# A change to a kernel

A Trainium2 kernel in Tile. Each change is traced through the code before it is run; then its result is given, and at the end why.

## The inputs

From the reference program:

~~~python
D_MODEL = 1024
BATCH = 1
SEQ = 256
DEPTH = 1
N_ATTN_HEADS = 8
HEAD_DIM = 64
ATTN_WIDTH = N_ATTN_HEADS * HEAD_DIM
N_RG_BLOCKS = 8
RG_WIDTH = 512
RG_BLOCK = RG_WIDTH // N_RG_BLOCKS
MIX_WIDTH = ATTN_WIDTH + RG_WIDTH
IN_COLS = 3 * ATTN_WIDTH + 2 * RG_WIDTH
DILATED_PATTERNS = ((128, 1), (512, 4), (2048, 16))
BAND_BLOCK = 64
ROPE_THETA = 10000.0
CONV_WIDTH = 4
CONV_PAD_LEFT = 2
CONV_PAD_RIGHT = 1
RG_C = 8.0
N_MEM = 256
N_CROSS_HEADS = 4
CROSS_HEAD_DIM = 128
CROSS_WIDTH = N_CROSS_HEADS * CROSS_HEAD_DIM
D_FF = 4 * D_MODEL
NORM_EPS = 1e-6
NEG_BIG = -1e30
DEPTH_2 = 2
N_BRANCH = 4
BRANCH_WIDTH = 256
MLA_HEADS = 4
MLA_Q_LORA = 384
MLA_KV_LORA = 128
MLA_NOPE = 64
MLA_ROPE = 32
MLA_V = 64
FNET_GROUPS = 4
FNET_GROUP_DIM = 64
DIFF_HEADS = 4
DIFF_HEAD_DIM = 32
HGRN_HEADS = 4
HGRN_KEY_DIM = 64
HGRN_VAL_DIM = 64
HGRN_CHUNK = 64
D_FF_2 = -(-8 * D_MODEL // (3 * 256)) * 256
Q_BLOCK = 128
EPS = 1e-6
IN_TOTAL = sum(IN_WIDTHS)
_drawn_inputs = setup_inputs
def setup_inputs(seed=0):
    out = dict(first_inputs(seed))
    for name, value in second_inputs(seed + 1).items():
        if name != "x":
            out[name + "_2"] = value
    return out
def setup_inputs(seed=0):
    import zlib
    import numpy as np
    out = dict(_drawn_inputs(seed))
    spreads = {}
    factors = {'rg_a_b': 8.0,
     'rg_x_b': 8.0,
     'norm_cross_g': 8.0,
     'norm_mem_g': 4.862,
     'mla_g_qa_2': 8.0,
     'mla_g_kva_2': 8.0,
     'mla_g_qn_2': 8.0,
     'mla_g_kn_2': 8.0,
     'diff_g_qn_2': 8.0,
     'diff_g_kn_2': 8.0,
     'diff_lk2_2': 3.487,
     'diff_g_sub_2': 8.0,
     'hgrn_g_on_2': 7.758,
     'ln_ffn_2': 3.156}
    for name, (base, spread) in spreads.items():
        noise = np.random.default_rng([zlib.crc32(name.encode()), seed]).standard_normal(out[name].shape)
        drawn = base * np.exp(spread * noise) if base else spread * noise
        out[name] = jnp.asarray(drawn.astype(out[name].dtype))
    for name, factor in factors.items():
        out[name] = (out[name] * factor).astype(out[name].dtype)
    return out
~~~

## The kernel

This version passes the check below. Parts that the changes do not touch are left out, as marked.

~~~python
import math
from contextlib import ExitStack
import numpy as np
import concourse.bass as bass
import concourse.tile as tile
from concourse import mybir
F32 = mybir.dt.float32
F32R = mybir.dt.float32r
BF16 = mybir.dt.bfloat16
I32 = mybir.dt.int32
U8 = mybir.dt.uint8
AF = mybir.ActivationFunctionType
OP = mybir.AluOpType
AX = mybir.AxisListType.X
PSUM = bass.MemoryType.PSUM
T = 256
D = 1024
KD = D // 128
EPS = 1e-6
FF2 = 2816
TB = 8
LAYERS = 2
BRANCHES = (1, 0, 2, 3)
OUT_ORDER = (4, 5, 6, 7, 0, 1, 2, 3)
NL, NX = 3, 4
NW = 5
SB = 8
WARM = 36
G4, H2 = 16, 12
A0, A1 = 2, 4
X0, X1 = 1, 3
D0, D1 = 2, 4
M0, M1 = 1, 2
HA, HR, HM, HN = 200, 100, 100, 400
OFF = {}
_o = 0
for _n, _w in (("c_q", 384), ("c_kv", 128), ("k_rope", 32), ("fnet", 256), ("dq", 256), ("dk", 256),
               ("dv", 256), ("hq", 256), ("hi", 256), ("hff", 256), ("hfb", 256), ("hg", 256),
               ("gate", 4096)):
    OFF[_n] = (_o, _w)
    _o += _w
def _cols(name):
    o, w = OFF[name]
    return np.arange(o, o + w)
def _forget_cols():
    f, b = _cols("hff").reshape(4, 64), _cols("hfb").reshape(4, 64)
    return np.stack([f, b], 1).reshape(-1)
def _krope_cols():
    o, _ = OFF["k_rope"]
    t1, t2 = np.arange(o, o + 16), np.arange(o + 16, o + 32)
    return np.concatenate([t2, t1, t2, t1, t1, t2, t1, t2])
def plan():
    p = []
    r = np.arange
    def f(key, idx, cols, order=None):
        p.append((key, idx, cols, "F" if order is None else order))
    def t(key, idx, cols):
        p.append((key, idx, cols, "T"))
    t("w_in", (0,), 1536 + r(512))
    f("w_in", (0,), r(512))
    f("w_in", (0,), 512 + r(512))
    t("w_in", (0,), 1024 + r(512))
    f("w_in", (0,), 2048 + r(512))
    f("w_ck", (0,), r(512))
    f("w_out", (0,), r(1024), OUT_ORDER)
    f("w_cq", (0,), r(512))
    t("w_cv", (0,), r(512))
    f("w_co", (0,), r(1024))
    f("w_mlp_in", (0,), r(4096))
    f("w_mlp_out", (0,), r(1024))
    for l in range(LAYERS):
        f("w_in_2", (l,), _forget_cols())
        t("w_in_2", (l,), _cols("fnet"))
        for n in ("hq", "hg", "dq", "dk", "c_kv"):
            f("w_in_2", (l,), _cols(n))
        f("w_in_2", (l,), _krope_cols())
        f("w_in_2", (l,), _cols("c_q"))
        t("w_in_2", (l,), np.concatenate([_cols("hi"), _cols("dv")]))
        for n in BRANCHES:
            w = 1024 if n != BRANCHES[-1] else 256
            for o in range(0, 1024, w):
                f("w_in_2", (l,), _cols("gate")[n * 1024 + o:n * 1024 + o + w])
                f("w_branch_2", (l, n), o + r(w))
        f("w_out_2", (l,), r(1024))
        f("w_gate_up_2", (l,), np.concatenate(
            [np.concatenate([j * 128 + r(128), FF2 + j * 128 + r(128)]) for j in range(FF2 // 128)]))
        f("w_down_2", (l,), r(1024))
    return p
def stream_array(inp):
    tiles = []
    for key, idx, cols, kind in plan():
        w = np.asarray(inp[key])[idx][:, cols]
        k, n = w.shape
        w = w.reshape(k // 128, 128, n)
        if not isinstance(kind, str):
            w, kind = w[list(kind)], "F"
        if kind == "F":
            w = w.reshape(k // 128, 128, n // 128, 128).transpose(2, 0, 1, 3).reshape(-1, 128, 128)
        else:
            w = w.reshape(k // 128, 128, n // 128, 128).transpose(0, 2, 1, 3).reshape(-1, 128, 128)
        tiles.append(w)
    a = np.concatenate(tiles, axis=0)
    assert a.shape[0] % TB == 0, a.shape
    return np.ascontiguousarray(a.reshape(-1, TB, 128, 128).transpose(0, 2, 1, 3)).reshape(-1, 128, TB * 128)
class Cols:
    def __init__(self):
        self.at, self.parts, self.n = {}, [], 0
    def add(self, name, a):
        a = np.ascontiguousarray(a, dtype=np.float32).reshape(128, -1)
        self.at[name] = (self.n, a.shape[1])
        self.parts.append(a)
        self.n += a.shape[1]
    def array(self):
        return np.concatenate(self.parts, axis=1)
def fm(v):
    v = np.asarray(v)
    return np.moveaxis(v.reshape((v.shape[0] // 128, 128) + v.shape[1:]), 0, 1)
def rep(v, n):
    return np.tile(np.asarray(v), n)
def mla_rows(odd):
    plain = np.arange(64)
    a, b = 64 + np.arange(16), 80 + np.arange(16)
    return np.concatenate([a, b, b, a, plain] if odd else [plain, a, b, b, a])
def params(inp):
    c = Cols()
    for n in ("norm_mix_g", "norm_mem_g", "norm_cross_g", "norm_mlp_g"):
        c.add(n, fm(inp[n][0]))
    c.add("norm_final_g", fm(inp["norm_final_g"]))
    f32 = np.float32
    c.add("invf", np.tile((f32(10000.0) ** (-np.arange(32, dtype=f32) / f32(32))).astype(f32), 4))
    c.add("conv_w", fm(np.asarray(inp["conv_w"])[0].T))
    c.add("conv_b", fm(inp["conv_b"][0]))
    for n in ("rg_a_b", "rg_x_b", "rg_lambda"):
        c.add(n, fm(np.asarray(inp[n])[0].reshape(2, 512).T).transpose(0, 2, 1))
    for l in range(LAYERS):
        c.add(f"ln_mix{l}", fm(inp["ln_mix_2"][l]))
        c.add(f"ln_ffn{l}", fm(inp["ln_ffn_2"][l]))
        c.add(f"g_qa{l}", fm(inp["mla_g_qa_2"][l]))
        c.add(f"g_kva{l}", fm(inp["mla_g_kva_2"][l]))
        g = np.asarray(inp["mla_g_qn_2"][l])
        g = np.stack([g[mla_rows(0)], g[mla_rows(1)]], 1)
        c.add(f"mqg{l}", g)
        g = np.asarray(inp["mla_g_kn_2"][l])
        c.add(f"mkn{l}", np.concatenate([g[:64], g[:64]]))
        c.add(f"mkr{l}", np.concatenate([rep(np.concatenate([g[80:96], g[64:80]]), 2), rep(g[64:96], 2)]))
        for n, a in (("dgq", "diff_g_qn_2"), ("dgk", "diff_g_kn_2")):
# ... lines 147 to 154 left out
def small_weights(inp, l):
    uq = np.asarray(inp["mla_w_uq_2"][l])
    cols = np.concatenate([h * 96 + mla_rows(h % 2) for h in range(4)])
    uq = uq[:, cols].reshape(3, 128, 512).transpose(1, 0, 2).reshape(128, 1536)
    ukv = np.asarray(inp["mla_w_ukv_2"][l])
    kn = np.concatenate([h * 128 + np.arange(64) for h in range(4)])
    return np.concatenate([uq, ukv[:, kn], ukv[:, kn + 64]], axis=1)
def gate_blocks(inp):
    a = [np.asarray(inp[n])[0].reshape(2, 4, 2, 64, 64) for n in ("rg_a_w", "rg_x_w")]
    a = np.stack(a, 0)
    return np.ascontiguousarray(a.transpose(3, 4, 0, 1, 2, 5)).reshape(2, 64, 16, 64)
def constants():
# ... lines 167 to 169 left out
    c.add("sgn", np.tile(np.repeat([-1.0, 1.0], 32), 2))
    c.add("ssum", np.tile(np.eye(64), (2, 2)))
# ... lines 172 to 210 left out
def masks():
    s = np.arange(128)
    m = np.zeros((128, 7, 128))
    for li in range(7):
        b = 1 << li
        m[:, li] = (s[:, None] // (2 * b) == s[None] // (2 * b)) & (s[:, None] // b != s[None] // b)
    return m.reshape(128, 7 * 128).astype(np.uint8)
def bc(ap, shape):
    return ap.to_broadcast(shape)
class Kern:
    def __init__(self, ctx, tc, a, pcols, ccols, depth=5, ahead=2):
# ... lines 222 to 225 left out
        pool = lambda n, b, **k: ctx.enter_context(tc.tile_pool(name=n, bufs=b, **k))
# ... lines 227 to 248 left out
    def g4(self, name, dt=F32, shape=None):
        return self.gp.tile(shape or [128, 4, T], dt, name=name, tag="g4", bufs=G4)
    def small(self, name, n, dt=F32):
        return self.sp.tile([128, 16], dt, name=name, tag="small", bufs=24)[:, :n]
    def ps(self, name):
        return self.px.tile([128, 512], F32, name=name, tag="px")
    def pso(self, name):
        return self.po.tile([128, 512], F32, name=name, tag="po")
    def psl(self, name):
        return self.pl.tile([128, 512], F32, name=name, tag="pl")
    def C(self, name):
        o, n = self.cc.at[name]
        return self.ct[:, o:o + n]
    def G(self, name):
        o, n = self.pc.at[name]
        return self.pt[:, o:o + n]
    def _dma(self):
        if self.nd >= self.nblk:
            return
        w = self.wp.tile([128, TB * 128], F32, name="w", tag="w", bufs=NW)
# ... lines 269 to 278 left out
    def _split(self):
# ... lines 280 to 286 left out
        hi = self.wp.tile([128, SB * 128], F32R, name="whi", tag="whi", bufs=4)[:, :size * 128]
        lo = self.wp.tile([128, SB * 128], F32R, name="wlo", tag="wlo", bufs=4)[:, :size * 128]
# ... lines 289 to 292 left out
    def wtile(self, n=1):
        t0, size = self.parts[self.pi]
        while self.ns < min(self.pi + 1 + self.ahead, len(self.parts)):
            self._split()
        o = self.ti - t0
        assert o + n <= size
        hi, lo = self.blk_split[self.pi]
        self.ti += n
        if o + n == size:
            self.blk_split.pop(self.pi)
            self.pi += 1
        return hi[:, o * 128:(o + n) * 128], lo[:, o * 128:(o + n) * 128]
    def segment(self, key, idx, ncols, kind):
        assert self.plan[self.seg] == (key, idx, ncols, kind), (self.plan[self.seg], key, idx, ncols, kind)
        self.seg += 1
    def mm3(self, out, wh, wl, xh, xl, first, last, shared=False):
        mm = self.nc.tensor.matmul
        mm(out, wh, xh, start=first, stop=False, skip_group_check=shared)
        mm(out, wh, xl, start=False, stop=False, skip_group_check=shared)
        mm(out, wl, xh, start=False, stop=last, skip_group_check=shared)
    def split(self, hi, lo, src, scale=1.0):
        nc = self.nc
        nc.scalar.activation(hi, src, AF.Copy, scale=scale)
        if isinstance(scale, float) and scale == 1.0:
            nc.vector.tensor_tensor(lo, src, hi.bitcast(F32), op=OP.subtract)
        else:
            nc.vector.scalar_tensor_tensor(lo, src, scale, hi.bitcast(F32), op0=OP.mult, op1=OP.subtract)
    def rpow(self, name, src, n, mul, add):
        v = self.small("v", n)
        self.nc.vector.tensor_scalar(v, src, mul, add, op0=OP.mult, op1=OP.add)
        r = self.small(name, n)
        self.last_pow = self.nc.gpsimd.tensor_tensor(r, v, self.mhalf[:, :n], op=OP.pow)
        return r
    def bcast(self, r, cols, name):
        out = self.ps(name).rearrange("p (c t) -> p c t", t=T)
        for i, s in enumerate(cols):
            for h in range(2):
                x = r[:, h, s]
                n = x.shape[1]
                if n == 1:
                    src = x.to_broadcast([128, 128])
                else:
                    src = self.sp.tile([128, n, 128 // n], F32, name="rep", tag="rep", bufs=4)
                    self.nc.vector.tensor_copy(src, x.rearrange("p (n o) -> p n o", o=1)
                                               .to_broadcast([128, n, 128 // n]))
                    src = src.rearrange("p n o -> p (n o)")
                self.nc.tensor.transpose(out[:, i, h * 128:h * 128 + 128], src, self.C("ident"))
        return out
    def token_sums(self, ps, squares):
        for h in range(2):
            for i, (s, e) in enumerate(squares):
                self.nc.tensor.matmul(ps[:, h], s[:, h * 128:h * 128 + 128], e,
                                      start=(i == 0), stop=(i == len(squares) - 1))
class Norm:
    def __init__(self, K, n=KD, eng=None):
        self.K, self.n, self.k, self.filled = K, n, 0, 0
        self.eng = eng or K.nc.vector
        self.acc = None
    def square(self, src, scale=None):
        K = self.K
        n = src.shape[1]
        o = self.filled % 2
        if o == 0:
            self.sq = K.h2("sq")
        assert o + n <= 2
        if scale is None:
            K.nc.scalar.activation(self.sq[:, o:o + n], src, AF.Square)
        else:
            for c in range(n):
                K.nc.scalar.activation(self.sq[:, o + c], src[:, c], AF.Square, scale=scale[:, c:c + 1])
        self.filled += n
        if self.filled % 2 == 0:
            sq = self.sq
            K.defer(lambda: self.add(sq))
    def add(self, sq):
        K = self.K
        self.k += 2
        if self.acc is None:
            self.acc = sq
        else:
            self.eng.tensor_tensor(self.acc, self.acc, sq, op=OP.add)
        if self.k == self.n:
            a = self.acc
            self.eng.tensor_tensor(a[:, 0], a[:, 0], a[:, 1], op=OP.add)
    def sums(self):
        K = self.K
        assert self.k == self.n
        st = K.ps("ss")[:, :2]
        K.token_sums(st.rearrange("p (h n) -> p h n", h=2), [(self.acc[:, 0], K.C("ones")[:, :1])])
        return st
    def spread(self, r, name):
        K = self.K
        p = K.bcast(r.rearrange("p (h n) -> p h n", h=2), [slice(0, 1)], name + "p")
        b = K.sp.tile([128, T], F32, name=name + "b", tag="rb", bufs=3)
        K.nc.scalar.activation(b, p[:, 0, :], AF.Copy)
        return b
def run(gen):
    for _ in gen:
        pass
def interleave(filler, gens):
    gens = list(gens)
    fill = iter(filler)
    more = True
    while more or gens:
        if more:
            more = next(fill, StopIteration) is not StopIteration
        gens = [g for g in gens if next(g, StopIteration) is not StopIteration]
def advance(gens):
    return [g for g in gens if next(g, StopIteration) is not StopIteration]
def urgent(tc, gen, offset):
    while True:
        with tc.high_priority(offset):
            if next(gen, StopIteration) is StopIteration:
                return
        yield
class Body(Kern):
    def h2(self, name, dt=F32):
        return self.gp.tile([128, 2, T], dt, name=name, tag="h2", bufs=H2)
    def own(self, name, shape=None):
        return self.gp.tile(shape or [128, 2, T], F32, name=name, tag=name, bufs=1)
    def defer(self, f, n=1):
        while len(self.deferred) <= n:
            self.deferred.append([])
        self.deferred[n].append(f)
    def tick(self):
        if self.deferred:
            for f in self.deferred.pop(0):
                f()
    def boundary(self):
        self.tick()
        self.flush()
    def flush(self):
        p, self.pend = self.pend, []
        for f, a in p:
            f(*a)
    def lin(self, key, idx, M, act, consume, K=KD, fine=False, half=False, m0=0):
        self.segment(key, idx, M * 128, "F")
        for m in range(0, M, 2):
            n = min(2, M - m)
            ps = self.psl("pl").rearrange("p (c t) -> p c t", c=2)
            one = fine and m + 2 >= M
            for c in range(n):
                for k in range(K):
                    wh, wl = self.wtile()
                    xh, xl = act(k)
                    self.mm3(ps[:, c, :], wh, wl, xh, xl, k == 0, k == K - 1)
                self.tick()
                if c == n - 1 or one:
                    self.flush()
                if one:
                    consume(m0 + m + c, ps[:, c:c + 1], 1)
                if half and c < n - 1:
                    yield
            if n == 1:
                self.tick()
            if not one:
                self.pend.append((consume, (m0 + m, ps[:, :n], n)))
            yield
    def lin_w(self, key, idx, M, act, consume, K=KD, fine=False):
        self.segment(key, idx, M * 128, "F")
        mm = self.nc.tensor.matmul
        for m in range(0, M, 2):
            ps = self.pw.tile([128, 2, 2, T], F32, name="pw", tag="pw")
            one = fine and m + 2 >= M
            for c in range(2):
                for k in range(K):
                    wh, wl = self.wtile()
                    x = act(k)
                    mm(ps[:, c], wh, x, start=k == 0, stop=False, skip_group_check=True)
                    mm(ps[:, c, 0], wl, x[:, 0], start=False, stop=k == K - 1, skip_group_check=True)
                self.tick()
                if c == 1 or one:
                    self.flush()
                if one:
                    consume(m + c, ps[:, c:c + 1], 1)
            if not one:
                self.pend.append((consume, (m, ps, 2)))
            yield
    def joined(self, ps, n, name):
        t = self.h2(name)[:, :n]
        self.nc.scalar.activation(t, ps[:, :, 1], AF.Copy)
        self.nc.vector.tensor_tensor(t, ps[:, :, 0], t, op=OP.add)
        return t
    def lin_k(self, key, idx, M, act, consume, K=KD):
        self.segment(key, idx, M * 128, "T")
        ps = [self.ps("plk").rearrange("p (c t) -> p c t", c=2) for _ in range(M // 2)]
        for k in range(K):
            wh, wl = self.wtile(M)
            xh, xl = act(k)
            for c in range(M):
                s = slice(c * 128, c * 128 + 128)
                self.mm3(ps[c // 2][:, c % 2], wh[:, s], wl[:, s], xh, xl, k == 0 and c % 2 == 0, k == K - 1, True)
            if k >= K - 2:
                self.tick()
        for c in range(0, M, 2):
            self.pend.append((consume, (c, ps[c // 2], 2)))
        yield
    def lin_t(self, key, idx, ncols, act, consume, K=KD, steps=2):
        self.segment(key, idx, ncols, "T")
        ps = [self.psl("pl") for _ in range(2)]
        mm = self.nc.tensor.matmul
        for k in range(K):
            wh, wl = self.wtile(ncols // 128)
            xh, xl = act(k)
            for h in range(2):
                o = ps[h][:, :ncols]
                s = slice(h * 128, h * 128 + 128)
                mm(o, xh[:, s], wh, start=(k == 0), stop=False)
                mm(o, xh[:, s], wl, start=False, stop=False)
                mm(o, xl[:, s], wh, start=False, stop=(k == K - 1))
            if k % 2:
                self.boundary()
                if k < K - 1 and (k + 1) % (K // steps) == 0:
                    yield
        for h in range(2):
            consume(h, ps[h][:, :ncols])
        yield
    def drive(self, items):
        active = []
        for it in items:
            what, g = it if isinstance(it, tuple) else ("run", it)
            if what in ("start", "begin"):
                if what == "start":
                    self.flush()
                active.append(g)
            elif what == "need":
                self.flush()
                run(g)
            else:
                for _ in (g() if what == "lin" else g):
                    active = advance(active)
    def softmax(self, ps, scale, bias=None, normalize=True):
        nc = self.nc
        number = isinstance(scale, float)
        mx = self.small("mx", 2)
        src = ps
        if bias is not None:
            src = self.h2("sb")
            for q in range(2):
                nc.vector.tensor_tensor_reduce(src[:, q], ps[:, q], bias[:, q], 1.0, -3.0e38,
                                               OP.add, OP.max, mx[:, q:q + 1])
        else:
            nc.vector.tensor_reduce(mx, ps, AX, OP.max)
        nm = self.small("nm", 2)
        if number:
            nc.vector.tensor_scalar(nm, mx, -scale, None, op0=OP.mult)
        else:
            nc.vector.scalar_tensor_tensor(nm, mx, -1.0, scale, op0=OP.mult, op1=OP.mult)
        p = self.h2("p")
        den = self.small("den", 2)
        for q in range(2):
            nc.scalar.activation(p[:, q], src[:, q], AF.Exp, bias=nm[:, q:q + 1],
                                 scale=scale if number else scale[:, q:q + 1], accum_out=den[:, q:q + 1])
        rd = self.small("rd", 2)
        nc.vector.reciprocal(rd, den)
        if normalize:
            for q in range(2):
                nc.vector.tensor_scalar(p[:, q], p[:, q], rd[:, q:q + 1], None, op0=OP.mult)
        return p, rd
    def times(self, p, r):
        for q in range(2):
            self.nc.scalar.activation(p[:, q], p[:, q], AF.Copy, scale=r[:, q:q + 1])
    def transpose_p(self, p):
        pt = self.ps("ptp").rearrange("p (k t) -> p k t", k=2)
        for k in range(2):
            for q in range(2):
                self.nc.tensor.transpose(pt[:, k, q * 128:q * 128 + 128], p[:, q, k * 128:k * 128 + 128],
                                         self.C("ident"))
        s = self.h2("pts")
        self.nc.scalar.activation(s, pt, AF.Copy)
        return s
    def swap(self, src, n):
        s = self.h2("sw")
        for b in range(0, 128, n):
            o = b ^ n
            self.nc.sync.dma_start(s[o:o + n], src[b:b + n])
        return s
    def square(self, src, name="sq"):
        s = self.h2(name)
        self.nc.scalar.activation(s, src, AF.Square)
        return s
    def setup(self):
        nc, a, cst = self.nc, self.a, self.cst
        self.h = cst.tile([128, KD, T], F32, name="h")
        self.misc = cst.tile([128, 512], F32, name="misc")
        self.pt = cst.tile([128, a["P"].shape[1]], F32, name="pt")
        self.ct = cst.tile([128, a["C"].shape[1]], F32, name="ct")
        self.xx = cst.tile([128, KD, 2, T], F32R, name="xx")
        self.xh, self.xl = self.xx[:, :, 0], self.xx[:, :, 1]
        z = cst.tile([128, 128], BF16, name="warm")
# ... lines 583 to 598 left out
    def setup_late(self):
        nc, a, cst = self.nc, self.a, self.cst
        self.gb = [self.g4(f"gb{i}", shape=[128, 8, 128]) for i in range(2)]
        for i in range(2):
            nc.gpsimd.memset(self.gb[i], 0.0)
            for s in range(2):
                nc.sync.dma_start(self.gb[i][64 * s:64 * s + 64, :, 64 * s:64 * s + 64],
                                    a["gw"][s, :, 8 * i:8 * i + 8])
    def load_mem(self):
        self.mem = [self.g4(f"mem{i}") for i in range(2)]
        for i in range(2):
            self.nc.sync.dma_start(self.mem[i], self.a["memT"][:, 4 * i:4 * i + 4])
    def derived(self):
# ... lines 612 to 616 left out
        nc.vector.tensor_tensor(ab, t, lam, op=OP.max)
        one = self.misc[:, 16:24]
        nc.gpsimd.memset(one, math.e)
        nab = self.small("l2", 8)
        nc.vector.tensor_scalar(nab, ab, -1.0, None, op0=OP.mult)
        u = self.small("l3", 8)
        nc.gpsimd.tensor_tensor(u, one, nab, op=OP.pow)
        d = self.small("l4", 8)
        nc.vector.tensor_scalar(d, u, 2.0, None, op0=OP.add)
# ... lines 626 to 652 left out
    def rope_tables(self):
# ... lines 654 to 657 left out
        def new():
            n[0] += 1
            return buf[(n[0] - 1) // 16][:, (n[0] - 1) % 16]
        def ts(x, s1, s2, o0, o1):
            y = new()
            g.tensor_scalar(y, x, s1, s2, op0=o0, op1=o1)
            return y
        def tt(x, y, op):
            z = new()
            g.tensor_tensor(z, x, y, op=op)
            return z
        MAGIC = 12582912.0
        def rnd(x, s):
            return ts(ts(x, s, MAGIC, OP.mult, OP.add), -MAGIC, 1.0, OP.add, OP.mult)
        def mul(x, s):
            return ts(x, s, 0.0, OP.mult, OP.add)
        C = (6.283203125, -1.7818063497543335e-05, 2.430837753308879e-10)
# ... lines 675 to 684 left out
        def turns(k, parts):
            w = mul(k, parts[0])
            w = tt(w, rnd(w, 1.0), OP.subtract)
            w = tt(w, mul(k, parts[1]), OP.add)
            return tt(w, mul(k, parts[2]), OP.add)
# ... lines 690 to 707 left out
        self.rope = cst.tile([128, 2, T], F32, name="rope")
    def rope_spread(self):
# ... lines 710 to 713 left out
        sel = self.gp.tile([128, 4, 128], F32, name="sel", tag="h2", bufs=H2)
# ... lines 715 to 723 left out
    def prep(self, src, k0, norm, g, xh, xl, n):
        for k in range(k0, k0 + n):
            self.split(xh[:, k], xl[:, k], src[:, k], scale=g[:, k:k + 1])
        norm.square(src[:, k0:k0 + n])
    def act(self, xh, xl):
        return lambda k: (xh[:, k], xl[:, k])
    def norm_later(self, norm, name, at=2, width=D):
        out = {}
        def first():
            out["r"] = self.rpow(name + "r", norm.sums(), 2, 1.0 / width, EPS)
        def second():
            out["b"] = norm.spread(out["r"], name)
        def ahead(f):
            with self.tc.high_priority(HN):
                f()
        self.defer(lambda: ahead(first), at)
        self.defer(lambda: ahead(second), at + 1)
        return out
    def bT(self, b, c=2):
        return b.rearrange("p (o t) -> p o t", o=1).to_broadcast([128, c, T])
    def block1(self):
        nc = self.nc
        V = nc.vector
# ... lines 747 to 749 left out
        for j in range(8):
            self.prep(h, j, n1, self.G("norm_mix_g"), self.xh, self.xl, 1)
        r1 = self.norm_later(n1, "n1", 1)
        self.derived()
        tables = self.rope_tables()
# ... lines 755 to 779 left out
        def c_u(k, ps, n):
            V.tensor_tensor(ut[:, k:k + n], ps, self.bT(r1["b"], n), op=OP.mult)
# ... lines 782 to 788 left out
        def c_rope(dst):
            def f(k, ps, n):
                qe = self.h2("qe")
                V.tensor_tensor(qe, ps, self.bT(r1["b"]), op=OP.mult)
                sw = self.swap(qe, 32)
                def later():
                    V.tensor_tensor(qe, qe, self.bT(self.rope[:, 0]), op=OP.mult)
                    V.tensor_tensor(sw, sw, self.bT(self.rope[:, 1]), op=OP.mult)
                    V.tensor_tensor(dst[:, k:k + 2], qe, sw, op=OP.add)
                self.defer(later)
            return f
# ... lines 800 to 833 left out
                last = nc.scalar.activation(s, tr, AF.Tanh)
                V.scalar_tensor_tensor(ti, ti, 1.0, uc, op0=OP.add, op1=OP.mult)
                yield
                nc.scalar.activation(e, e, AF.Identity, bias=1.0)
                V.scalar_tensor_tensor(tr, s, 1.0, e, op0=OP.add, op1=OP.mult)
                V.scalar_tensor_tensor(e, tr, 4.0, e, op0=OP.subtract, op1=OP.mult)
                V.tensor_tensor(ti, ti, e, op=OP.mult)
                pre.append((tr, ti, s, e))
                yield
            with self.tc.issue_after(last.ins):
                for tr, ti, s, e in pre:
                    nc.scalar.activation(s, s, AF.Sqrt, scale=1.0 / 16)
            yield
            for z, (tr, ti, s, e) in enumerate(pre):
                V.tensor_tensor(ti, ti, s, op=OP.mult)
                nc.scalar.activation(e, e, AF.Identity, bias=self.minus, scale=-0.5)
                for k in range(4):
                    if z == 0:
                        V.tensor_tensor_scan(tr[:, k], e[:, k], ti[:, k], 0.0, OP.mult, OP.subtract)
                    else:
                        V.tensor_tensor_scan(tr[:, k, ::-1], e[:, k, ::-1], ti[:, k, ::-1], 0.0,
                                             OP.mult, OP.subtract)
                yield
            self.hh = pre[0][0]
            V.tensor_tensor(self.hh, pre[0][0], pre[1][0], op=OP.add)
        rg = urgent(self.tc, rglru(), HR)
        def late():
            self.load_mem()
            for _ in range(3):
                yield
            self.rope_spread()
            yield
        yt = self.g4("yt")
        def c_y(k, ps, n):
            y = yt[:, k:k + 2]
            V.tensor_tensor(y, ps, self.bT(r1["b"]), op=OP.mult)
            w = self.h2("yw")
            nc.scalar.activation(w, y, AF.Square, scale=math.sqrt(0.044715))
            V.scalar_tensor_tensor(w, w, 1.0, y, op0=OP.add, op1=OP.mult)
            nc.scalar.activation(w, w, AF.Tanh, scale=math.sqrt(2 / math.pi))
            V.scalar_tensor_tensor(y, w, 1.0, y, op0=OP.add, op1=OP.mult)
        vv = self.g4("vv", shape=[128, 2, 512])
        def c_v(half, ps):
            nc.scalar.activation(vv[:, half], ps, AF.Copy, scale=r1["r"][:, half:half + 1])
        mix_h = [self.g4(f"mxh{i}", F32R) for i in range(2)]
        mix_l = [self.g4(f"mxl{i}", F32R) for i in range(2)]
        lnc = self.h2("lnc")
        o, n = self.cc2.at["lnc"]
        nc.sync.dma_start(lnc.rearrange("p q t -> p (q t)"), self.a["C2"][:, o:o + n])
        def attention():
            yield
            live = {}
            po = None
            for s in range(8 + A1):
                if s < 8:
                    c, r0 = divmod(s, 2)
                    r = slice(64 * r0, 64 * r0 + 64)
                    ps = self.ps("sc").rearrange("p (q t) -> p q t", q=2)
                    for q in range(2):
                        nc.tensor.matmul(ps[:, q], qr[r, c, q * 128:q * 128 + 128], kr[r, c], start=True, stop=True)
                    live[s] = self.softmax(ps, 0.125, lnc)[0]
                if 0 <= s - A0 < 8:
                    live[s - A0] = self.transpose_p(live[s - A0])
                if 0 <= s - A1:
                    hd = s - A1
                    if hd % 4 == 0:
                        po = self.pso("po").rearrange("p (c t) -> p c t", c=2)
                    pt = live.pop(hd)
                    o = po[64 * (hd % 2):64 * (hd % 2) + 64, (hd // 2) % 2]
                    for k in range(2):
                        nc.tensor.matmul(o, vv[:, k, hd * 64:hd * 64 + 64], pt[:, k], start=(k == 0), stop=(k == 1))
                    if hd % 4 == 3:
                        i = 2 * (hd // 4)
                        self.split(mix_h[0][:, i:i + 2], mix_l[0][:, i:i + 2], po)
                yield
        def rec():
            for i in (0, 2):
                y = yt[:, i:i + 2]
                V.tensor_tensor(y, y, self.hh[:, i:i + 2], op=OP.mult)
                self.split(mix_h[1][:, i:i + 2], mix_l[1][:, i:i + 2], y, scale=0.5)
            yield
        ck = self.g4("ck")
        cv = self.g4("cv", shape=[128, 2, 512])
        mact = lambda k: (mh[k // 4][:, k % 4], ml[k // 4][:, k % 4])
        def c_ck(k, ps, n):
            V.tensor_tensor(ck[:, k:k + 2], ps, self.bT(rm["b"]), op=OP.mult)
        def c_cv(half, ps):
            nc.scalar.activation(cv[:, half], ps, AF.Copy, scale=rm["r"][:, half:half + 1])
        lw = lambda c: self.lin("w_in", (0,), 4, x, c, half=True)
        mp = mem_prep()
        at = urgent(self.tc, attention(), HA)
        self.drive([("begin", late()), ("begin", rg), lw(c_rope(qr)), ("begin", mp), lw(c_rope(kr)),
                    ("start", at), self.lin_t("w_in", (0,), 512, x, c_v, steps=4), lw(c_y),
                    self.lin("w_ck", (0,), 4, mact, c_ck, half=True), ("need", rg), ("need", rec()), ("need", at)])
        self.flush()
        n2 = Norm(self)
        xact = self.act(self.xh, self.xl)
        def residual(norm, g, scale=None, also=None):
            def f(k, ps, n):
                hs = h[:, k:k + n]
                if scale is None:
                    V.tensor_tensor(hs, ps, hs, op=OP.add)
                else:
                    t = self.joined(ps, n, "rs")
                    V.tensor_tensor(t, t, self.bT(scale["b"], n), op=OP.mult)
                    V.tensor_tensor(hs, hs, t, op=OP.add)
                self.prep(h, k, norm, g, self.xh, self.xl, n)
                if also:
                    also[0].square(hs, also[1][:, k:k + n])
            return f
        self.residual = residual
        xmix = lambda k: (mix_h[OUT_ORDER[k] // 4][:, k % 4], mix_l[OUT_ORDER[k] // 4][:, k % 4])
        run(self.lin("w_out", (0,), 8, xmix,
                     residual(n2, self.G("norm_cross_g")), fine=True))
        self.flush()
        r2 = self.norm_later(n2, "n2")
        cq = self.g4("cq")
        def c_cq(k, ps, n):
            V.tensor_tensor(cq[:, k:k + n], ps, self.bT(r2["b"], n), op=OP.mult)
        ch, cl = self.g4("ch", F32R), self.g4("cl", F32R)
        def cross():
            live = {}
            po = None
            for s in range(4 + X1):
                if s < 4:
                    ps = self.ps("sc").rearrange("p (q t) -> p q t", q=2)
                    for q in range(2):
                        nc.tensor.matmul(ps[:, q], cq[:, s, q * 128:q * 128 + 128], ck[:, s], start=True, stop=True)
                    live[s] = self.softmax(ps, float(128 ** -0.5))[0]
                if 0 <= s - X0 < 4:
                    live[s - X0] = self.transpose_p(live[s - X0])
                if 0 <= s - X1:
                    hd = s - X1
                    if hd % 2 == 0:
                        po = self.pso("po").rearrange("p (c t) -> p c t", c=2)
                    pt = live.pop(hd)
                    for k in range(2):
                        nc.tensor.matmul(po[:, hd % 2], cv[:, k, hd * 128:hd * 128 + 128], pt[:, k],
                                         start=(k == 0), stop=(k == 1))
                    if hd % 2:
                        self.split(ch[:, hd - 1:hd + 1], cl[:, hd - 1:hd + 1], po)
                yield
        at = urgent(self.tc, cross(), HA)
        self.drive([self.lin("w_cq", (0,), 4, xact, c_cq, half=True), ("start", at),
                    self.lin_t("w_cv", (0,), 512, mact, c_cv, steps=4), ("need", at)])
        n3 = Norm(self)
        run(self.lin("w_co", (0,), 8, self.act(ch, cl), residual(n3, self.G("norm_mlp_g")), K=4, fine=True))
        self.flush()
        r3 = self.norm_later(n3, "n3")
        hid = [self.g4(f"hd{i}", F32R, [128, 2, 2, T]) for i in range(16)]
        def c_mlp(k, ps, n):
            t = self.joined(ps, n, "rl")
            t2 = self.h2("rl2")
            V.scalar_tensor_tensor(t2, t, 0.0, t, op0=OP.max, op1=OP.mult)
            self.split(hid[k // 2][:, :, 0], hid[k // 2][:, :, 1], t2)
        run(self.lin_w("w_mlp_in", (0,), 32, lambda k: self.xx[:, k], c_mlp))
        self.flush()
        b3 = r3["b"]
        V.tensor_tensor(b3, b3, b3, op=OP.mult)
        n4, n5 = Norm(self), Norm(self)
        gg = self.misc[:, 240:248]
        V.tensor_tensor(gg, self.G("norm_final_g"), self.G("ln_mix0"), op=OP.mult)
        run(self.lin_w("w_mlp_out", (0,), 8, lambda k: hid[k // 2][:, k % 2],
                     residual(n4, gg, scale=r3, also=(n5, self.G("norm_final_g"))), K=32, fine=True))
        self.flush()
        return n4, n5
    def between(self, n4, n5):
        V, h = self.nc.vector, self.h
        out = {}
        def first():
            r4 = self.rpow("n4r", n4.sums(), 2, 1.0 / D, EPS)
            s = self.small("n5s", 2)
            V.tensor_tensor(s, n5.sums(), r4, op=OP.mult)
            V.tensor_tensor(s, s, r4, op=OP.mult)
            r5 = self.rpow("n5r", s, 2, 1.0 / D, EPS)
            out["r4"] = r4
            out["r"] = self.small("n45", 2)
            V.tensor_tensor(out["r"], r5, r4, op=OP.mult)
        def second():
            out["b"] = n4.spread(out["r"], "n45")
            out["b4"] = n4.spread(out["r4"], "n4")
        def third():
            for k in range(KD):
                V.scalar_tensor_tensor(h[:, k], h[:, k], self.G("norm_final_g")[:, k:k + 1], out["b4"],
                                       op0=OP.mult, op1=OP.mult)
                if k % 2:
                    yield
        self.defer(first, 2)
        self.defer(second, 3)
        self.closing = third()
        return out
    def hgrn_bounds(self):
        V = self.nc.vector
        lb = self.G("lb").rearrange("p (l n) -> p l n", l=2)
        d = self.small("lbd", 4)
        V.tensor_tensor(d, lb[:, 1], lb[:, 0], op=OP.subtract)
        t = self.small("lbt", 4)
        self.nc.scalar.activation(t, d, AF.Tanh, scale=0.5)
        self.cA = self.misc[:, 200:208].rearrange("p (a b) -> p a b", a=2)
        self.cB = self.misc[:, 208:216].rearrange("p (a b) -> p a b", a=2)
        V.memset(self.cA[:, 0], 0.5)
        V.memset(self.cB[:, 0], 0.5)
        V.tensor_scalar(self.cB[:, 1], t, -0.25, 0.25, op0=OP.mult, op1=OP.add)
        V.tensor_scalar(self.cA[:, 1], t, 0.25, 0.75, op0=OP.mult, op1=OP.add)
        self.cN = self.misc[:, 216:224].rearrange("p (a b) -> p a b", a=2)
        V.tensor_scalar(self.cN, self.cB, -1.0, None, op0=OP.mult)
    def diff_lambdas(self):
        nc, V = self.nc, self.nc.vector
        lq = self.h2("lq")
        lq = lq.rearrange("p c t -> p (c t)")[:, :256]
        a = self.a["lq"]
        nc.sync.dma_start(lq, bass.AP(tensor=a.tensor, offset=a.offset, ap=[[0, 128], [1, 256]]))
        q = lq.rearrange("p (l n i d) -> p l n i d", l=2, n=2, i=2)
        pr = self.h2("lqp").rearrange("p c t -> p (c t)")[:, :128].rearrange("p (l n d) -> p l n d", l=2, n=2)
        for l in range(2):
            V.tensor_tensor(pr[:, l], q[:, l, :, 0], q[:, l, :, 1], op=OP.mult)
        sm = self.small("lqs", 4)
        V.tensor_reduce(sm, pr.rearrange("p l n d -> p (l n) d"), AX, OP.add)
        e = self.small("lqe", 4)
        ec = self.misc[:, 224:228]
        nc.gpsimd.memset(ec, math.e)
        nc.gpsimd.tensor_tensor(e, ec, sm, op=OP.pow)
        self.lam = self.misc[:, 232:234]
        for l in range(2):
            init = 0.8 - 0.6 * math.exp(-0.3 * l)
            V.tensor_tensor(self.lam[:, l:l + 1], e[:, 2 * l:2 * l + 1], e[:, 2 * l + 1:2 * l + 2], op=OP.subtract)
            V.tensor_scalar(self.lam[:, l:l + 1], self.lam[:, l:l + 1], init, None, op0=OP.add)
    def layer(self, l, rx, nxt):
        nc = self.nc
        V = nc.vector
        h = self.h
        x = self.act(self.xh, self.xl)
        sw = [self.g4(f"sw{i}") for i in range(2)]
        for i in range(2):
            nc.sync.dma_start(sw[i].rearrange("p c t -> p (c t)"), self.a["S"][l, :, i * 1024:(i + 1) * 1024])
        sw = [w.rearrange("p c t -> p (c t)") for w in sw]
        uq = lambda k, hd: (sw[0], sw[1])[(k * 512 + hd * 128) // 1024][:, (k * 512 + hd * 128) % 1024:][:, :128]
        ukn, uv = sw[1][:, 512:768], sw[1][:, 768:1024]
        lam_init = 0.8 - 0.6 * math.exp(-0.3 * l)
        tabs, dt = self.g4("tabs"), self.g4("dt")
        o, _ = self.cc2.at["qtab"]
        nc.sync.dma_start(tabs[:, :3].rearrange("p c t -> p (c t)"), self.a["C2"][:, o:o + 3 * T])
        o, _ = self.cc2.at["dcos"]
        nc.sync.dma_start(dt[:, 0:3:2], bass.AP(tensor=self.a["C2"].tensor, offset=self.a["C2"].offset + o,
                                                ap=[[self.a["C2"].shape[1], 128], [0, 2], [1, T]]))
        nc.sync.dma_start(dt[:, 1:4:2], bass.AP(tensor=self.a["C2"].tensor, offset=self.a["C2"].offset + o + T,
                                                ap=[[self.a["C2"].shape[1], 128], [0, 2], [1, T]]))
        tq, tk = tabs[:, 0:2], tabs[:, 2]
        for i in range(2):
            V.tensor_scalar(tq[:, i], tq[:, i], self.G(f"mqg{l}")[:, i:i + 1], None, op0=OP.mult)
        V.tensor_scalar(tk, tk, self.G(f"mkr{l}"), None, op0=OP.mult)
        for i, n in enumerate(("dgq", "dgk")):
            V.tensor_scalar(dt[:, 2 * i], dt[:, 2 * i], self.G(f"{n}{l}"), None, op0=OP.mult)
            V.tensor_scalar(dt[:, 2 * i + 1], dt[:, 2 * i + 1], self.G(f"{n}s{l}"), None, op0=OP.mult)
        gc = self.small("gc", 2)
        V.tensor_scalar(gc[:, 0:1], self.G(f"g_sub{l}"), 1.0 - lam_init, None, op0=OP.mult)
        V.tensor_scalar(gc[:, 1:2], self.G(f"g_on{l}"), 0.5, None, op0=OP.mult)
        oh = [self.g4(f"oh{i}", F32R) for i in range(2)]
        ol = [self.g4(f"ol{i}", F32R) for i in range(2)]
        def out_split(n, src):
            i, o = divmod(2 * n, 4)
            self.split(oh[i][:, o:o + 2], ol[i][:, o:o + 2], src)
        def scaled(dst):
            def f(k, ps, n):
                V.tensor_tensor(dst[:, k:k + n], ps, self.bT(rx["b"], n), op=OP.mult)
            return f
# ... lines 1100 to 1105 left out
        vh = self.g4("vh", shape=[128, 2, 512])
        at = [self.g4(f"at{i}", shape=[128, 8, 128]) for i in range(2)]
        tots = [self.sp.tile([128, 512 >> i], F32, name=f"tot{i}", tag=f"tot{i}", bufs=1) for i in range(2)]
        def c_forget(k, ps, n):
            t = self.h2("zt")
            V.tensor_tensor(t, ps, self.bT(rx["b"]), op=OP.mult)
            nc.scalar.activation(t, t, AF.Tanh, scale=0.5)
            for c in range(2):
                i = k + c
                a, b = self.cA[:, l, i:i + 1], self.cB[:, l, i:i + 1]
                nc.scalar.activation(fz[:, i], t[:, c], AF.Identity, bias=a, scale=b)
                nc.scalar.activation(hk[:, i], t[:, c], AF.Identity, bias=b, scale=self.cN[:, l, i:i + 1])
        def c_hq(j, ps, n):
            for par in range(2):
                r, o = slice(64 * par, 64 * par + 64), slice(64 - 64 * par, 128 - 64 * par)
                V.tensor_tensor(q0[r, par::2], ps[r], rx["b"][r].rearrange("p (o t) -> p o t", o=1)
                                .to_broadcast([64, 2, T]), op=OP.mult)
                nc.scalar.activation(q0[o, par::2], q0[r, par::2], AF.Copy)
        def c_hg(j, ps, n):
            V.tensor_tensor(hgt, ps, self.bT(rx["b"]), op=OP.mult)
            nc.scalar.activation(hgt, hgt, AF.Tanh, scale=0.5)
        def hgrn():
            ad, ao = at
            V.tensor_tensor(hq, q0, fz, op=OP.mult)
            yield
# ... lines 1131 to 1142 left out
            mk = self.sp.tile([128, 1024], U8, name="mk", tag="rb", bufs=3)[:, :896]
            nc.sync.dma_start(mk, self.a["M"])
            for li in range(7):
                B = 1 << li
                nb = 512 // B
                qz = self.gp.tile([128, 4, T], F32, name="qz", tag="qz", bufs=2)
                nc.gpsimd.memset(qz, 0.0)
                for z in range(2):
                    half = lambda a: a[rows[z]].rearrange("p h (n s b) -> p (h n) s b", s=2, b=B)[:, :, 1 - z]
                    nc.scalar.activation(half(qz), half(hq), AF.Copy)
                for hp in range(2):
                    ps = self.ps("ph").rearrange("p (k t) -> p k t", k=4)
# ... lines 1155 to 1161 left out
                    def view(a, o, *dims):
                        a = a[rows[z]]
                        return bass.AP(tensor=a.tensor, offset=a.offset + o, ap=[list(a.ap[0]), *dims])
# ... lines 1165 to 1211 left out
            def stack(dst, src, order):
                parts = [self.h2("dhi", F32R), self.h2("dlo", F32R)]
                self.split(*parts, src)
                for r0 in range(4):
                    for i, p in enumerate(order):
                        nc.sync.dma_start(dst[r0 // 2][32 * i:32 * i + 32, r0 % 2::2].bitcast(F32),
                                          parts[p][32 * r0:32 * r0 + 32].bitcast(F32))
# ... lines 1219 to 1258 left out
        def c_kv(j, ps, n):
            V.tensor_tensor(ckv, ps[:, 0], rx["b"], op=OP.mult)
        def c_kr(j, ps, n):
            V.tensor_tensor(kro, ps[:, 0], rx["b"], op=OP.mult)
# ... lines 1263 to 1358 left out
        fx = self.own("fx")
        def c_vh(half, ps):
            nc.scalar.activation(vh[:, half], ps, AF.Copy, scale=rx["r"][:, half:half + 1])
        def c_fx(half, ps):
            nc.scalar.activation(fx[:, half], ps, AF.Copy, scale=rx["r"][:, half:half + 1])
        def fnet():
            dft = self.own("dft")
            o, _ = self.cc2.at["dft"]
            nc.sync.dma_start(dft.rearrange("p s n -> p (s n)"), self.a["C2"][:, o:o + 2 * T])
            pf = self.ps("pf").rearrange("p (c t) -> p c t", c=2)
# ... lines 1369 to 1374 left out
            py = self.ps("py").rearrange("p (c t) -> p c t", c=2)
# ... lines 1376 to 1387 left out
        L = (l,)
# ... lines 1389 to 1391 left out
        def c_gate(n, m):
            if m == 0:
                gates[n] = [self.g4(f"gt{i}") for i in range(2)]
            def f(k, ps, c):
                t = self.h2("gz")
                V.tensor_tensor(t, ps, self.bT(rx["b"]), op=OP.mult)
                i, o = divmod(k, 4)
                nc.scalar.activation(gates[n][i][:, o:o + 2], t, AF.Tanh, scale=0.5)
            return f
# ... lines 1401 to 1405 left out
            def f(k, ps, c):
                i, o = divmod(k, 4)
                g, a = gates[n][i][:, o:o + c], acc[i][:, o:o + c]
                if n == BRANCHES[0]:
                    V.scalar_tensor_tensor(a, g, 1.0, ps, op0=OP.add, op1=OP.mult)
                else:
                    V.scalar_tensor_tensor(g, g, 1.0, ps, op0=OP.add, op1=OP.mult)
                    V.tensor_tensor(a, a, g, op=OP.add)
                if n == BRANCHES[-1]:
                    self.split(mh[i][:, o:o + c], ml[i][:, o:o + c], a, scale=0.5)
            return f
        mixers = {n: urgent(self.tc, m, HM) for n, m in ((3, hgrn()), (2, diff()), (0, mla()), (1, fnet()))}
        items = [self.lin(k2, L, 4, x, c_forget), self.lin_t(k2, L, 256, x, c_fx), ("start", mixers[1]), self.lin(k2, L, 2, x, c_hq), ("start", mixers[3]),
                 self.lin(k2, L, 2, x, c_hg), self.lin(k2, L, 2, x, scaled(dqe)), self.lin(k2, L, 2, x, scaled(dke)),
                 ("start", mixers[2]),
                 self.lin(k2, L, 1, x, c_kv), self.lin(k2, L, 1, x, c_kr), self.lin(k2, L, 3, x, scaled(cq)),
                 ("start", mixers[0]),
                 self.lin_t(k2, L, 512, x, c_vh)]
        for n in BRANCHES:
            if n == BRANCHES[2] and self.closing:
                items.append(("begin", self.closing))
                self.closing = None
            M = 8 if n != BRANCHES[-1] else 2
            for m in range(0, 8, M):
                items.append(("lin", lambda n=n, m=m, M=M: self.lin(k2, L, M, x, c_gate(n, m), m0=m)))
                items.append(("need", mixers[n]))
                items.append(("lin", lambda n=n, m=m, M=M: self.lin(
                    "w_branch_2", (l, n), M,
                    lambda k: (oh[n // 2][:, 2 * (n % 2) + k], ol[n // 2][:, 2 * (n % 2) + k]), c_merge(n, m),
                    K=2, m0=m)))
        self.drive(items)
        self.flush()
        n6 = Norm(self)
        run(self.lin("w_out_2", L, 8, lambda k: (mh[k // 4][:, k % 4], ml[k // 4][:, k % 4]),
                     self.residual(n6, self.G(f"ln_ffn{l}")), fine=True))
        self.flush()
        r6 = self.norm_later(n6, "n6")
        fw = [self.g4(f"fw{i}", F32R, [128, 2, 2, T]) for i in range(11)]
        def c_glu(k, ps, n):
            t = self.joined(ps, n, "gl")
            V.tensor_tensor(t[:, 0], t[:, 0], r6["b"], op=OP.mult)
            nc.scalar.activation(t[:, 0], t[:, 0], AF.Silu)
            V.tensor_tensor(t[:, 1], t[:, 0], t[:, 1], op=OP.mult)
            f = fw[k // 4][:, k // 2 % 2]
            self.split(f[:, 0], f[:, 1], t[:, 1])
# ... lines 1451 to 1469 left out
    def block2(self, n4, n5, out):
# ... lines 1471 to 1474 left out
        for l in range(LAYERS):
            last = l == LAYERS - 1
            norm = None if last else Norm(self)
            def nxt(r6, last=last, norm=norm, l=l):
                if not last:
                    return self.residual(norm, self.G(f"ln_mix{l + 1}"), scale=r6)
                def f(k, ps, n):
                    t = self.joined(ps, n, "rs")
                    V.tensor_tensor(t, t, self.bT(r6["b"], n), op=OP.mult)
                    V.tensor_tensor(t, t, h[:, k:k + n], op=OP.add)
                    self.nc.sync.dma_start(out[:, k:k + n], t)
                return f
            run(self.layer(l, rx, nxt))
            self.flush()
            if not last:
                rx = self.norm_later(norm, "nx")
def emit(tc, a, pcols, ccols, out):
    with ExitStack() as ctx:
        K = Body(ctx, tc, a, pcols, ccols)
        K.block2(*K.block1(), out)
# ... lines 1495 to 1510 left out
def kernel(**inputs):
# ... lines 1512 to 1516 left out
    for name, x in arr.items():
        x = np.ascontiguousarray(x)
        arrays[f"in_{name}_dram"] = x
        a[name] = nc.dram_tensor(f"in_{name}_dram", x.shape, mybir.dt.from_np(x.dtype), kind="ExternalInput").ap()
    out = nc.dram_tensor("out_0_dram", (128, KD, T), F32, kind="ExternalOutput").ap()
# ... lines 1522 to 1527 left out
~~~

## The check

Each version is built for the chip and then run in the instruction-level simulator with its race detector on. The run must end, and the outputs must be finite and agree with the reference within bounds. A version can fail by a data race, a semaphore race, a deadlock, NaN or inf, wrong values, a read of memory that it has not written, or a refusal by the build. The simulator fills memory that was never written with NaN and refuses most reads of bytes that still belong to an earlier tile. Tile gives a tile its slot at its first write; tiles of one tag take their slots in the order in which the code first writes them, while other ready work may be reordered; a deadlock over slots is found when the kernel is built.

## Change 1, to the kernel above

~~~diff
--- before.py
+++ after.py
@@ -26,7 +26,7 @@
 NW = 5
 SB = 8
 WARM = 36
-G4, H2 = 16, 12
+G4, H2 = 16, 10
 A0, A1 = 2, 4
 X0, X1 = 1, 3
 D0, D1 = 2, 4
@@ -437,7 +437,7 @@
                     xh, xl = act(k)
                     self.mm3(ps[:, c, :], wh, wl, xh, xl, k == 0, k == K - 1)
                 self.tick()
-                if c == n - 1 or one:
+                if c == n - 1 or one or half:
                     self.flush()
                 if one:
                     consume(m0 + m + c, ps[:, c:c + 1], 1)
@@ -946,12 +946,14 @@
         run(self.lin("w_out", (0,), 8, xmix,
                      residual(n2, self.G("norm_cross_g")), fine=True))
         self.flush()
-        r2 = self.norm_later(n2, "n2")
+        r2 = self.norm_later(n2, "n2", 1)
         cq = self.g4("cq")
         def c_cq(k, ps, n):
             V.tensor_tensor(cq[:, k:k + n], ps, self.bT(r2["b"], n), op=OP.mult)
         ch, cl = self.g4("ch", F32R), self.g4("cl", F32R)
         def cross():
+            yield
+            yield
             live = {}
             po = None
             for s in range(4 + X1):
@@ -974,7 +976,7 @@
                         self.split(ch[:, hd - 1:hd + 1], cl[:, hd - 1:hd + 1], po)
                 yield
         at = urgent(self.tc, cross(), HA)
-        self.drive([self.lin("w_cq", (0,), 4, xact, c_cq, half=True), ("start", at),
+        self.drive([("begin", at), self.lin("w_cq", (0,), 4, xact, c_cq, half=True),
                     self.lin_t("w_cv", (0,), 512, mact, c_cv, steps=4), ("need", at)])
         n3 = Norm(self)
         run(self.lin("w_co", (0,), 8, self.act(ch, cl), residual(n3, self.G("norm_mlp_g")), K=4, fine=True))
~~~

### Trace

1. The diff, hunk by hunk:
- `H2` goes from 12 to 10, so tag `h2` has 10 slots of [128, 2, 256].
- `lin` also flushes `self.pend` at c = 0 when `half` is set. This affects qr, kr, yt, `w_ck` and `w_cq`.
- `norm_later(n2, "n2", 1)` puts `first` and `second` one tick earlier.
- `cross` gains two leading `yield`s.
- `("begin", at)` moves ahead of `w_cq`, so `cross` advances during it. The buffers concerned include `cq`, `ck`, `cv`, tags `px` and `po`, and `ch`/`cl`.

2. Space: fewer `h2` slots only free SBUF. Does a holder run short? In `attention`, `live` spans A1 = 4 steps: about five of p/pts, plus `lnc`, `sb` and one `yw`, which is roughly 8. `cross` holds at most about four. Two norm squares add little. `hgrn`, `diff`, `mla` and `rglru` are partly left out, so their peaks cannot be counted. The printed holders fit 10.

3. The half flush, `w_in` qr: does `later` run before `self.rope` exists? `late()` yields three times before `self.rope_spread()`, so the fourth advance calls it, at the yield of m = 2, c = 1. qr(0,2) is now flushed at m = 2, c = 0, after that tick. `self.defer(later)` lands in list 1. The tick at m = 2, c = 1 pops list 0; then `rope_spread` is called; then kr's first tick runs `later`. On the printed lines the call precedes it. The body of `rope_spread` is partly left out.

4. Does the c = 0 flush reach `r1["b"]` too early? `self.tick()` stands before `self.flush()`, and `lin_k` ticks at k = 6 and 7. If `c_u` goes through it, `first` has run by the second tick and `second` by the third, at m = 0, c = 0 at the latest, before the flush. The call for `c_u` is in a left-out part. For `w_ck`, the flush brings `c_y` and `c_ck` forward by one tile; `rm` comes from `mem_prep`, which is left out.

5. `norm_later` at 1 for n2: does `sums` meet `assert self.k == self.n`? At the end of `w_out`, `consume(4,2)` is flushed at m = 6, c = 0. The c = 1 tick then runs add23, leaving [add45], and `consume(7)` appends add67. The lists become [add45], [add67, first], [second]. In `w_cq`, tick 1 runs add45, tick 2 runs add67 and then `first` with k = 8, and tick 3 (m = 2, c = 0) runs `second`. The assertion holds.

6. The first `c_cq`: it is appended at the end of m = 0 and flushed at m = 2, c = 0, immediately after tick 3. `r2["b"]` exists and `cq[:, 0:2]` is written. This closes by `self.tick()` preceding `if c == n - 1 or one or half:`.

7. `cross` against `cq`. `w_cq` yields four times (m = 0: c = 0, c = 1; m = 2: c = 0, c = 1). The advances are:
- 1 and 2: the bare yields.
- 3: s = 0, reads `cq[:, 0]`, written in step 6.
- 4: s = 1, reads `cq[:, 1]`, written.

In `lin_t`, K = 8 and steps = 4, so yields come at k = 1, 3, 5, then one after the consumes. At k = 1 `self.boundary()` flushes `c_cq(2, 2)`, and then s = 2 reads `cq[:, 2]`. `cq` closes.

8. `cross` against `cv`. X1 = 3, so `hd = s - X1` is 0 at s = 3. Advance 6 is the yield at k = 3, giving s = 3: `nc.tensor.matmul(po[:, hd % 2], cv[:, k, hd * 128:hd * 128 + 128], pt[:, k], ...)` reads `cv[:, 0, 0:128]` and `cv[:, 1, 0:128]`. Who wrote them? Only `c_cv`, through `consume(h, ps[h][:, :ncols])`, which stands after the whole k loop. That is after k = 7, so nothing has written `cv` yet.

9. The next advance, k = 5, gives s = 4, hd = 1, and reads `cv[:, :, 128:256]`, still unwritten. Only the final yield follows the consumes, giving s = 5. Before the change `cross` started after `w_cq`: s = 0, 1, 2 fell at k = 1, 3, 5, and s = 3 fell after `c_cv`. Two yields were inserted where four advances were gained, so `cross` is two steps too early.

10. Could Tile's dependencies order it? They follow recorded accesses in program order: the read is traced first, so the later `c_cv` write can only become a write after a read. `cv` has no slot from an earlier write either, and `g4` slots previously carried other tiles. `high_priority` moves ready work and cannot make a later write feed an earlier read.

11. Remaining places: `ck` is written in block1's earlier drive, and `self.flush()` follows that drive. `ch`/`cl` are read by `w_co` only after `("need", at)`. PSUM `po` still takes one tile per two heads.

12. Weighing: the `cv` reads for heads 0 and 1 precede any write on every schedule. A slot shortage at H2 = 10 in unseen mixers is only possible. The forecast is a read of memory that was never written, met at the head-0 product of cross attention.

Verdict before the run: it reads memory that it has not written, or goes out of bounds (chance of passing: 3 in 100).

### Result

The version read memory that it had not written, or went out of bounds.

~~~text
RuntimeError: Attempt to read data for sbuf tensor cv_487 (id: 100) accessed memory that's potentially conflicting with
  - s_934 (line 250, 
~~~

## Trying a fix

Step 8 found this: `cv_487` is `cv`, read for head 0 at s = 3 before `c_cv` writes it; its bytes likely last held `s_934`, though the message is cut. `X1 = 5` puts the first `cv` read at advance 8, after both consumes, and keeps the early scores.

~~~diff
--- before.py
+++ after.py
@@ -29,5 +29,5 @@
 G4, H2 = 16, 10
 A0, A1 = 2, 4
-X0, X1 = 1, 3
+X0, X1 = 1, 5
 D0, D1 = 2, 4
 M0, M1 = 1, 2
~~~

With two leading yields, s = 5 falls on `lin_t`'s final yield, after both `c_cv` calls, so head 0 reads written bytes; heads 1 to 3 follow under `need`. All four heads may now wait as `pts`, so `live` peaks at four tiles, with six more tiles of tag `h2` written between head 0's `pts` and its use, within 10 slots. The build already got past the mixers' slots. Wrong values or a race hidden behind the first fault remain possible. Chance of passing: 87 in 100.

The patched version passed the check.

The run confirms that the patched version passes the check; it was not run on a chip. The patch cures the fault and gives up none of the change: the early scores stay, with up to four `pts` tiles held at once. "six more tiles of tag `h2`" is false: s = 2 and s = 3 write a `p` and a `pts` each and s = 4 one `pts`, five in all. The printed code shows no other place to mend.

## Why change 1 failed

The rule comes from the check as stated: the simulator refuses most reads of bytes that still belong to an earlier tile, and a tile gets its slot at its first write, so unwritten `cv` holds none. In the passing kernel `("start", at)` stood after `w_cq`, so s = 3 came after `c_cv`.

A chip would be harmed too (not run): by the code's order the matmul precedes the write and takes other bytes.

The trace in hindsight. The forecast was right, and steps 8 and 9 decided it. The "two steps too early" of step 9 matches the patched version's move of X1 from 3 to 5.

Steps 2, 3 and 4 rested partly on left-out lines: the holders in unseen mixers, the body of `rope_spread`, the call for `c_u`, and `mem_prep`. The patched version keeps `H2 = 10`, the half flush and the earlier `norm_later`, and passes. The slot shortage held open in step 12 therefore does not occur in its build, and as a combination those hunks hold in the simulator; no run tested one of them alone.

To carry over. When a generator's start is moved ahead of another item in `drive`, count the advances gained against the yields and pipeline depth added, and check that the first read of each tile still follows the consume that writes it.
